# A change to a kernel

A Trainium2 kernel in raw Bass. Each change is traced through the code before it is run; then its result is given, and at the end why.

## The inputs

From the reference program:

~~~python
D_MODEL = 1024
BATCH = 1
SEQ = 512
DEPTH = 1
CHUNK = 64
EPS = 1e-6
SSD_WIDTH = D_MODEL // 2
SSD_HEAD_DIM = 64
SSD_HEADS = SSD_WIDTH // SSD_HEAD_DIM
SSD_GROUPS = 2
SSD_HEADS_PER_GROUP = SSD_HEADS // SSD_GROUPS
SSD_STATE = 128
CONV_WIDTH = 4
SSD_CONV_CH = SSD_WIDTH + 2 * SSD_GROUPS * SSD_STATE
DIFF_WIDTH = D_MODEL - SSD_WIDTH
DIFF_HEADS = 4
DIFF_VDIM = DIFF_WIDTH // DIFF_HEADS
DIFF_QKDIM = DIFF_VDIM // 2
ROPE_DIM = DIFF_QKDIM // 4
ROPE_THETA = 500000.0
Q_BLOCK = 128
QK_COLS = DIFF_HEADS * 2 * DIFF_QKDIM
SPLITS = (SSD_WIDTH,
          SSD_WIDTH + SSD_CONV_CH,
          SSD_WIDTH + SSD_CONV_CH + SSD_HEADS,
          SSD_WIDTH + SSD_CONV_CH + SSD_HEADS + QK_COLS,
          SSD_WIDTH + SSD_CONV_CH + SSD_HEADS + 2 * QK_COLS)
IN_COLS = SPLITS[-1] + DIFF_WIDTH
MIX_WIDTH = SSD_WIDTH + DIFF_WIDTH
PEER_HEADS = 8
N_KEYS = 128
N_EXPERTS = N_KEYS * N_KEYS
PEER_KEY_DIM = 256
PEER_HALF = PEER_KEY_DIM // 2
PEER_TOPK = 16
def setup_inputs(seed: int = 0) -> dict:
    key = jax.random.key(seed)
    ks = jax.random.split(key, 24)
    f32 = jnp.float32
    nrm = lambda k, shape, sc: jax.random.normal(k, shape, f32) * sc
    L = DEPTH
    dt0 = jnp.exp(jax.random.uniform(ks[5], (L, SSD_HEADS), f32) * (math.log(0.1) - math.log(0.001)) + math.log(0.001))
    return {
        'x': nrm(ks[0], (BATCH, SEQ, D_MODEL), 1.0),
        'mix_norm_w': 1.0 + nrm(ks[1], (L, D_MODEL), 0.05),
        'w_in': nrm(ks[2], (L, D_MODEL, IN_COLS), D_MODEL ** -0.5),
        'conv_w': nrm(ks[3], (L, CONV_WIDTH, SSD_CONV_CH), CONV_WIDTH ** -0.5),
        'conv_b': nrm(ks[4], (L, SSD_CONV_CH), 0.02),
        'dt_bias': dt0 + jnp.log(-jnp.expm1(-dt0)),
        'a_log': jnp.log(jax.random.uniform(ks[6], (L, SSD_HEADS), f32, 1.0, 16.0)),
        'd_skip': 1.0 + nrm(ks[7], (L, SSD_HEADS), 0.1),
        'ssd_norm_w': 1.0 + nrm(ks[8], (L, SSD_WIDTH), 0.05),
        'q_norm_w': 1.0 + nrm(ks[9], (L, DIFF_QKDIM), 0.05),
        'k_norm_w': 1.0 + nrm(ks[10], (L, DIFF_QKDIM), 0.05),
        'lambda_q1': nrm(ks[11], (L, DIFF_QKDIM), 0.1),
        'lambda_k1': nrm(ks[12], (L, DIFF_QKDIM), 0.1),
        'lambda_q2': nrm(ks[13], (L, DIFF_QKDIM), 0.1),
        'lambda_k2': nrm(ks[14], (L, DIFF_QKDIM), 0.1),
        'subln_w': 1.0 + nrm(ks[15], (L, DIFF_VDIM), 0.05),
        'w_out': nrm(ks[16], (L, MIX_WIDTH, D_MODEL), MIX_WIDTH ** -0.5),
        'ffn_norm_w': 1.0 + nrm(ks[17], (L, D_MODEL), 0.05),
        'peer_w_q': nrm(ks[18], (L, D_MODEL, PEER_HEADS * PEER_KEY_DIM), D_MODEL ** -0.5),
        'peer_sub_keys': nrm(ks[19], (L, PEER_HEADS, 2, N_KEYS, PEER_HALF), PEER_HALF ** -0.5),
        'peer_u': nrm(ks[20], (L, N_EXPERTS, D_MODEL), D_MODEL ** -0.5),
        'peer_v': nrm(ks[21], (L, N_EXPERTS, D_MODEL), 0.5),
    }
def setup_inputs(seed=0):
    import zlib
    import numpy as np
    out = dict(_drawn_inputs(seed))
    spreads = {}
    factors = {}
    for name, (base, spread) in spreads.items():
        noise = np.random.default_rng([zlib.crc32(name.encode()), seed]).standard_normal(out[name].shape)
        drawn = base * np.exp(spread * noise) if base else spread * noise
        out[name] = __import__('jax').numpy.asarray(drawn.astype(out[name].dtype))
    for name, factor in factors.items():
        out[name] = (out[name] * factor).astype(out[name].dtype)
    return out
~~~

## The kernel

This version passes the check below. Parts that the changes do not touch are left out, as marked.

~~~python
import math
import numpy as np
import concourse.bass as bass
from concourse import mybir
from contextlib import ExitStack
F32 = mybir.dt.float32
I32 = mybir.dt.int32
U32 = mybir.dt.uint32
ALU = mybir.AluOpType
ACT = mybir.ActivationFunctionType
AXX = mybir.AxisListType.X
P = 128
SEQ, DM = 512, 1024
NB = SEQ // P
KC = DM // P
HALF = 512
# ... lines 17 to 19 left out
CB = CONVC // P
# ... lines 21 to 24 left out
PH, TOPK, NKEY, NEXP = 8, 16, 128, 128 * 128
NSLOT = PH * TOPK
NEG = -3.0e38
NHALFW = 4
RING = 5
LAG = 44
MORE = 8
HB = NB // 2
HT = HB * P
UNIT = 2 * TOPK
NUNIT = HB * NSLOT // UNIT
# ... lines 36 to 38 left out
LATE = 5
# ... lines 40 to 43 left out
C_ID, C_IOTA, C_TRI, C_COS, C_SIN = 0, 128, 256, 384, 384 + NB * RD
NCONST = C_SIN + NB * RD
V_MIX, V_SSD, V_SUB, V_CW, V_CB = 0, 8, 12, 13, 13 + CB * CONVW
V_FIRST = V_CB + CB
NCOLP = V_FIRST + TOPK
COVER = (0, 2, 16), (2, 4, 8), (4, 8, 4), (8, 16, 2)
NCAND = sum((end - first) * n for first, end, n in COVER)
FIRST_OF = [sum((min(a, end) - first) * n for first, end, n in COVER if first < a) for a in range(TOPK)]
def bc(ap, axis, n):
    a = ap.unsqueeze(axis)
    shape = list(a.shape)
    shape[axis] = n
    return a.broadcast_to(shape)
# ... lines 57 to 74 left out
def work_order():
    on = lambda names, b: [(n, b) for n in names.split()]
    many = lambda name, first, end: [(name, i) for i in range(first, end)]
    stream = row_stream()
    place = [0]
    def rows(m):
        out = []
        while place[0] < len(stream) and (m or stream[place[0]][0] not in ("ru", "rv")):
            item = stream[place[0]]
            m -= item[0] in ("ru", "rv")
            out.append(item)
            place[0] += 1
        return out
# ... lines 88 to 95 left out
    def attention(first, end, after, between):
        out = on("A", first) + on("A", first + 1) + between[:1] + on("c", first) + between[1:]
        for i in range(first, end):
            ended = [i // DH - 1] if i > first and i % DH == 0 else []
            out += on("B", i)
            for b in ended:
                out += on("N", b)
            if i + 2 < end:
                out += on("A", i + 2)
            if i + 1 < end:
                out += on("c", i + 1)
            for b in ended:
                out += on("n2", b)
            then = after.get(i, [])
            out += then[:1] + on("C", i) if ended else on("C", i)
            if (i + 1) % DH == 0:
                out += on("nq", i // DH)
            out += then[1:] if ended else then
        return out
    after = {i: many("x", 9 + i, min(10 + i, 16)) for i in range(8)}
    after[4] += on("T", 0)
    after[7] += on("N n2", 1) + on("R0", 0) + on("T", 1) + many("cv", 8, 10) + on("R0", 1) + many("cv", 10, 12) + on("R1 Q", 0)
    after[7] += many("cv", 12, 14) + on("F", 0) + on("R1 Q", 1) + on("U", 0) + on("F", 1) + on("k", 2) + on("k", 3) + on("U", 1)
    o += attention(0, 8, after, on("x", 8))
    def pick(n):
        b, q = n // 4, n % 4
        return many("r", b * PH + 2 * q, b * PH + 2 * q + 2) + on("y", n)
    o += many("cv", 14, 16) + many("W", 0, 4) + many("K", 0, 2) + on("ks k1", 1) + many("W", 4, 8) + many("K", 2, 4)
    o += pick(0) + on("z", 2) + on("k2", 1) + on("S1", 2) + on("z", 3) + many("qt", 4, 6) + rows(4)
    o += on("q", 2) + on("S2", 2) + on("q", 3) + on("S3", 2) + rows(3) + on("S1", 3) + on("qs q1", 1) + rows(2)
    o += on("v", 2) + on("q2", 1) + on("v", 3) + rows(2) + on("S2", 3) + many("qt", 6, 8) + on("S3", 3) + rows(2)
    at_start = many("W", 8, 9) + rows(2)
    first, second, keys = pick(1)
    between = {9: [first], 10: [second], 12: [keys]}
    after = {}
    for i in range(8, 16):
        after[i] = many("W", i + 1, min(i + 2, 16)) + (between[i] if i in between else rows({8: 4, 11: 1, 13: 3, 14: 4, 15: 0}[i]))
        if i == 12:
            after[i] += on("T", 2)
    after[15] += on("N n2", 3) + rows(2) + on("R0", 2) + on("T", 3) + rows(4) + on("R0", 3) + rows(4) + on("R1 Q", 2)
    after[15] += rows(2) + on("F", 2) + rows(3) + on("R1 Q", 3) + on("U", 2) + many("K", 4, 6) + on("F", 3) + many("K", 6, 8) + on("U", 3) + rows(7)
# ... lines 137 to 157 stand in the diff
    o += work[w:]
    g = 0
    for k, j in enumerate(range(FIRSTJ, NKEY)):
        if g + 1 < NGRP:
            o += on("oh", g + 1)
        if k >= 3:
            o += [("gm", n) for n in range(max(0, g - 3), g) if ("gm", n) not in o]
        o += on("gl", j) + on("og", g)
        g += 1
        if k == 2:
            o += on("sel", 1)
        o += on("gw", j - 1)
        o += rows(2 + (k % 4 == 0))
    o += on("gm", NGRP - 1) + on("gw", NKEY - 1)
    left = 2 * LATE * UNIT - place_of_row()
    first, second, keys = pick(LATE)
    o += rows(left // 2) + [first] + rows(left // 4) + [second] + rows(left // 8) + [keys]
    for n in range(LATE + 1, NUNIT):
        first, second, keys = pick(n)
        o += rows(16) + [first] + rows(16) + [second] + rows(16) + [keys] + rows(16)
    o += rows(NSLOT * 2 * HB) + on("fin", 0)
    return o
def block_program(nc, x, w_in, w_out, w_q, keys_t, u, u_t, v, rows, ffn_w, cols, consts, out, away, x_kept):
    ctx = ExitStack()
    with ctx:
        def sb(name, shape, dt=F32):
            return ctx.enter_context(nc.sbuf_tensor(name, shape, dt))
        def sem(name):
            return ctx.enter_context(nc.semaphore(name))
        X = sb("X", [P, NB, DM])
        Y = sb("Y", [P, NB, DM])
        T8 = sb("T8", [P, 2, KC, HT])
        BIG = sb("BIG", [P, NKEY * HT])
        place = [0]
        first_of = {}
        def part(n, name=None):
            if name:
                first_of[name] = place[0]
            place[0] += n
            return BIG[:, place[0] - n:place[0]]
# ... lines 198 to 208 left out
        QT = part(DH * HT, "QT").rearrange("p (h n) -> p h n", h=DH)
# ... lines 210 to 224 left out
        place[0] = FREEJ * HT
        SCA0 = part(4 * HALF).rearrange("p (a n) -> p a n", a=4)
        V = part(NB * HALF, "V").rearrange("p (b n) -> p b n", b=NB)
        KT = part(DH * SEQ).rearrange("p (h n) -> p h n", h=DH)
        SCA1 = part(4 * HALF).rearrange("p (a n) -> p a n", a=4)
        SC = [SCA0, SCA1, V, KT]
        SCR = BIG[:, place[0]:]
        SCRJ = place[0] // HT
        HBUF = BIG[:, :].rearrange("p (j t) -> p j t", t=HT)
        ISELS = SCR[:, 1152:1664].rearrange("p (b j k) -> p b j k", b=HB, j=2)
        CONST = sb("CONST", [P, 2 * P])
        COLS = sb("COLS", [P, NCOLP])
        IDENT = CONST[:, C_ID:C_ID + P]
        IOTA = CONST[:, C_IOTA:C_IOTA + NKEY]
# ... lines 239 to 250 left out
        SMALL = sb("SMALL", [P, 64])
        TOPV = SMALL[:, 32:64].rearrange("p (j k) -> p j k", j=2)
# ... lines 253 to 255 left out
        RS = sb("RS", [P, 3, DH])
        NSQ = sb("NSQ", [P, NB, NG + DH])
        LAM = sb("LAM", [P, 6])
        LT = TMP[:, 0, 0:QKD]
        WC = sb("WC", [P, 8])
        G = sb("G", [P, NB, NSLOT])
        IDX = sb("IDX", [P, HB, NSLOT], I32)
        H = sb("H", [P, 2, UNIT])
# ... lines 264 to 288 stand in the diff
        ld_x = [sem(f"ld_x{i}") for i in range(NB)]
        ld_id, ld_par, ld_fw, ld_keys, ones_set = (sem(n) for n in ("ld_id", "ld_par", "ld_fw", "ld_keys", "ones_set"))
        w_full = [sem(f"w_full{i}") for i in range(NHALFW)]
        sq_done, rs_half, rs_done, y_ready, t_full, t_done = (sem(n) for n in (
            "sq_done", "rs_half", "rs_done", "y_ready", "t_full", "t_done"))
        proj_full, proj_free, fill_full, fill_done, conv_done, xc_done, halo_done = (sem(n) for n in (
            "proj_full", "proj_free", "fill_full", "fill_done", "conv_done", "xc_done", "halo_done"))
        dt_step, dt_act, da_ready = sem("dt_step"), sem("dt_act"), sem("da_ready")
        dab_ready, ssd_in, ssd_in_free, seg_full, seg_ready, seg_exp = (sem(n) for n in (
            "dab_ready", "ssd_in", "ssd_in_free", "seg_full", "seg_ready", "seg_exp"))
        m_ready, xdt_ready, y_full, yoff_full, st_full, y_free, st_ready, y_sq = (sem(n) for n in (
            "m_ready", "xdt_ready", "y_full", "yoff_full", "st_full", "y_free", "st_ready", "y_sq"))
        qk_ready, qk_sq = sem("qk_ready"), sem("qk_sq")
        ut_full, ut_done = sem("ut_full"), sem("ut_done")
        sc_full, mx_ready, exp_done, at_ready, att_full, att_done, pv_full, o_sq = (sem(n) for n in (
            "sc_full", "mx_ready", "exp_done", "at_ready", "att_full", "att_done", "pv_full", "o_sq"))
        yrs_half, yrs_done = sem("yrs_half"), sem("yrs_done")
# ... lines 306 to 311 stand in the diff
        oh_i, oh_abs, oh_ja, gb_full, gm_done, gc_done, gw_done = (sem(n) for n in (
            "oh_i", "oh_abs", "oh_ja", "gb_full", "gm_done", "gc_done", "gw_done"))
        u_in, v_in = [sem(f"u_in{i}") for i in range(NS)], [sem(f"v_in{i}") for i in range(NS)]
        hd_full, ge_done, vd_full = sem("hd_full"), sem("ge_done"), sem("vd_full")
        out_ready, stored, sc_away, sc_back = (sem(n) for n in ("out_ready", "stored", "sc_away", "sc_back"))
        x_away, x_back = sem("x_away"), sem("x_back")
        dve_seq, lam_step, lam_act = sem("dve_seq"), sem("lam_step"), sem("lam_act")
        ORDER = work_order()
        nth = lambda names: {s: i for i, s in enumerate(s for s in ORDER if s[0] in names)}
        JOB = {s: n for s, n in nth(("x", "dt", "acs", "z", "q", "k", "v", "qt")).items()}
        fills = [s for s in JOB if s[0] == "x" and s[1] >= CB]
        JOB = {s: n for n, s in enumerate(s for s in JOB if s not in fills)}
        NORMS, TURNS, ROOTS = nth(("N", "F")), nth(("T",)), nth(("q1", "k1", "N"))
        SQUARES, RES = nth(("qs", "ks")), nth(("R0", "R1"))
        ROWSEQ = nth(("ru", "rv"))
        KW, JS, done = {}, {}, [0, 0]
        for step, i in ORDER:
            if step == "gl":
                KW[i] = NTOK * done[1]
                done[0] += 1
            elif step == "gm":
                JS[i] = done[0]
# ... lines 334 to 341 stand in the diff
        rows_until = lambda step: sum(s[0] in ("ru", "rv") for s in ORDER[:POS[step]])
        FIRST_V = rows_until(("gm", NGRP - 1))
        def spaces():
            def opened(step, name, at, guard, end):
                return first_of[name] + at, rows_until(step) + RING + 1, guard, end
            tile = lambda name, at: ("gl", min(FIRSTJ, (first_of[name] + at) // HT - 1))
            early = [
# ... lines 349 to 352 left out
            for m in range(2):
                early[m].append((("r", 23), "V", m * DM, (chosen, CHOSEN[("r", 23)] + 1)))
# ... lines 355 to 359 left out
        def ring_places():
            free, found, count, last_in = list(range(RING)), [], [0] * (RING + MORE), {}
            left, now, opened = [list(sp) for sp in SPACES], [None] * MORE, {}
            for s, step in enumerate(ROWSEQ):
                for m in range(MORE):
                    if now[m] and POS[step] > POS[now[m][3]]:
# ... lines 366 to 374 left out
                at = now[k - RING][0] if k >= RING else None
                found.append((k, count[k], last_in.get(k), at, opened.pop(k, None)))
                last_in[k] = s
                if at is not None:
                    LAST_IN[(k, at)] = s
            return found
        PLACES = ring_places()
# ... lines 382 to 387 left out
        def row_place(s):
            k, _, _, at, _ = PLACES[s]
# ... lines 390 to 399 left out
        in_x = [(w_in, COL_XBC), (w_in, COL_XBC + HALF)]
        zqkv = [(w_in, COL_Z), (w_in, COL_Q), (w_in, COL_K), (w_in, COL_V)]
        wo = [(w_out, 0), (w_out, HALF)]
        wq = [(w_q, i * HALF) for i in range(4)]
# ... lines 404 to 414 left out
        def _(sp):
            for b in range(NB):
                sp.dma_start(X[:, b, :], x[b * P:(b + 1) * P, :]).then_inc(ld_x[b], 16)
                if b == 1:
                    sp.dma_start(CONST[:], consts[:, 0:2 * P]).then_inc(ld_id, 16)
            sp.dma_start(COLS[:], cols).then_inc(ld_par, 16)
            sp.dma_start(WDT.rearrange("p (c n) -> p c n", n=NH),
                         w_in[:, COL_DT:COL_DT + NH].rearrange("(c p) n -> p c n", p=P)).then_inc(ld_par, 16)
            sp.dma_start(TRIC, consts[:, 2 * P:NCONST]).then_inc(ld_par, 16)
            sp.dma_start(ROWS, rows).then_inc(ld_par, 16)
            for n, (mat, c0) in enumerate(tiles):
                if n == 2:
                    sp.wait_ge(t_full, 2 * NB)
                    sp.dma_start(KEYS, keys_t).then_inc(ld_keys, 16)
                if n == 18:
                    sp.wait_ge(st_full, NB)
                    sp.dma_start(KEYS_A, keys_t[:, PH:2 * PH, :]).then_inc(ld_keys, 16)
                if n in (8, 18):
                    sp.wait_ge(y_free, 6 if n == 8 else 12)
                    sp.dma_start(FW, ffn_w).then_inc(ld_fw, 16)
                if n == 22:
# ... lines 436 to 442 stand in the diff
                    s = (2 * n + half) % NHALFW
                    src = mat[half * 4 * P:(half + 1) * 4 * P, c0:c0 + HALF].rearrange("(c p) n -> p c n", p=P)
                    sp.dma_start(W[:, s, :].rearrange("p (c n) -> p c n", n=HALF), src).then_inc(w_full[s], 16)
            sp.wait_ge(y_ready, y_count(2, NB - 1))
            sp.dma_start(x_kept, X[:, HB:NB, :].rearrange("p b n -> p (b n)")).then_inc(x_away, 16)
            for j in range(NKEY):
                if j == 2:
                    sp.wait_ge(ks_full, 16)
                if j >= NS:
                    sp.wait_ge(hd_full, j - NS + 1)
                sp.dma_start(STREAM[j % NS], u_t[j]).then_inc(u_in[j % NS], 16)
# ... lines 454 to 465 stand in the diff
                        sp.dma_start(X[:, HB:NB, :].rearrange("p b n -> p (b n)"), x_kept).then_inc(x_back, 16)
                    sp.wait_ge(vd_full, j - NS + 1)
                sp.dma_start(STREAM[j % NS], v_j[j]).then_inc(v_in[j % NS], 16)
            for b in range(HB):
                sp.wait_ge(used, ROWSEQ[("rv", (b + 1) * NSLOT - 1)] + 1)
                sp.dma_start(out[b * P:(b + 1) * P, :], X[:, b, :]).then_inc(stored, 16)
            for b in range(HB, NB):
                sp.wait_ge(out_ready, b - HB + 1)
                sp.dma_start(out[b * P:(b + 1) * P, :], X[:, b, :]).then_inc(stored, 16)
            sp.wait_ge(stored, 16 * NB)
        @block.tensor
        def _(pe):
# ... lines 478 to 483 left out
            def transpose_block(kind, b):
                pe.wait_ge(y_ready, y_count(kind, b))
                for c in range(2):
                    if kind == 0:
                        j = t_count(kind, b) + c
# ... lines 489 to 491 left out
                    elif kind == 1:
                        bank = bank_01(c, t_done, t_count(kind, b) + c + 1)
                    else:
                        bank = bank_01(c, ut_done, 2 * b + c + 1)
                    for i in range(4):
                        last = nc.tensor.transpose(bank[:, i * P:(i + 1) * P],
                                                   Y[:, b, (4 * c + i) * P:(4 * c + i + 1) * P], IDENT)
                    last.then_inc(ut_full if kind == 2 else t_full, 1)
# ... lines 500 to 611 left out
            for step, i in ORDER:
# ... lines 613 to 695 left out
                elif step == "gl":
                    if i == 0:
                        pe.wait_ge(ks_done, 16)
                        pe.wait_ge(y_ready, y_count(1, NB - 1))
                        pe.wait_ge(att_done, 16)
                    pe.wait_ge(u_in[i % NS], 16 * (i // NS + 1))
# ... lines 702 to 709 left out
                    last.then_inc(hd_full, 1)
# ... lines 711 to 744 left out
            pe.wait_ge(ge_done, NKEY)
            pe.wait_ge(gw_done, len(WEIGHED))
            for j in range(3, NKEY):
                pe.wait_ge(v_in[j % NS], 16 * (j // NS + 1))
# ... lines 749 to 752 left out
        def _(act):
            act.wait_ge(ones_set, 1)
            nc.scalar.activation(RS[:, 0, 0:1], ONES[:, 0:1], ACT.Sqrt)
            for b in (0, 2, 3):
                act.wait_ge(ld_x[b], 16)
                nc.scalar.activation(Y[:, b, :], X[:, b, :], ACT.Square, accum_out=SS[:, b:b + 1]).then_inc(sq_done, 1)
# ... lines 759 to 769 left out
            for step, i in ORDER:
# ... lines 771 to 778 left out
                elif step == "cv":
                    act.wait_ge(conv_done, i + 1)
                    nc.scalar.activation(XC[:, i % CB, :], XC[:, i % CB, :], ACT.Silu,
                                         bias=COLS[:, V_CB + i % CB:V_CB + i % CB + 1]).then_inc(xc_done, 1)
# ... lines 783 to 836 left out
                elif step == "qt":
                    half, dst, b = i // 4, (QT, KT)[(i // 2 + i // 4) % 2], i % 2
                    at = (b if dst is QT else 2 * half + b) * P
                    drain_bank(dst[:, :, at:at + P], view=lambda t: t[:, :].rearrange("p (h n) -> p h n", n=P))
# ... lines 841 to 884 left out
                elif step == "K":
                    act.wait_ge(ks_full, i + 1)
                    nc.scalar.activation(SC[i // 8 * 2 + i % 2][:, i % 8 // 2, :], PS[i % 2][:, :], ACT.Copy)\
                        .then_inc(ks_done, 1)
                elif step == "e":
                    b, q = i // 4, i % 4
                    g = G[:, b, q * UNIT:(q + 1) * UNIT] if b < HB else G[:, b, :]
                    act.wait_ge(g_raw, RAW[i] + 1)
# ... lines 893 to 896 left out
                elif step == "gl":
                    act.wait_ge(hd_full, i + 1)
# ... lines 899 to 906 left out
                elif step == "gm" and JS[i] < NKEY:
                    if i == 0:
                        act.wait_ge(chosen, 2 * PH + 2 * LATE)
                        act.wait_ge(sc_away, 16)
                        act.wait_ge(idx_ready, LATE)
                        act.wait_ge(selt_done, 2 * HB)
# ... lines 913 to 941 left out
        def _(dve):
            seq = [0]
            def link(ins):
                seq[0] += 1
                ins.then_inc(dve_seq, 1)
                dve.wait_ge(dve_seq, seq[0])
            tt, ts, stt = nc.vector.tensor_tensor, nc.vector.tensor_scalar, nc.vector.scalar_tensor_tensor
# ... lines 949 to 951 left out
            def evacuate_transposes(kind, b):
                for c in range(2):
# ... lines 954 to 957 left out
                    if kind == 0:
                        w = COLS[:, V_MIX + 4 * c:V_MIX + 4 * c + 4]
                        tt(dst, src, bc(w, 2, P), ALU.mult).then_inc(t_done, 1)
                    else:
                        tt(dst, src, bc(WC[:, 4 * c:4 * c + 4], 2, P), ALU.mult).then_inc(t_done, 1)
# ... lines 963 to 967 left out
            for half in range(2):
# ... lines 969 to 972 left out
                for b in (2 * half, 2 * half + 1):
                    ts(Y[:, b, :], X[:, b, :], SS[:, b:b + 1], None, ALU.mult).then_inc(y_ready, 1)
# ... lines 975 to 987 left out
            ts(DTS[:, 2], DTS[:, 1], 1.0, None, ALU.add).then_inc(dt_step, 1)
# ... lines 989 to 997 left out
            stt(DA[:, :, :], DT[:, :, :], -1.0, bc(AH[:, :], 1, NB), ALU.mult, ALU.mult).then_inc(da_ready, 1)
            for i in range(2):
# ... lines 1000 to 1002 left out
                nc.vector.reduce_sum(LAM[:, i:i + 1], LT, AXX).then_inc(lam_step, 1)
# ... lines 1004 to 1029 left out
            def norm_and_rotate(src, col, root, first, half):
                nw = ROWS[:, col:col + QKD]
                dve.wait_ge(yrs_done, root + 1)
                for b in range(2):
# ... lines 1034 to 1046 left out
                    dve.wait_ge(qk_ready, first + b + 1)
            def ssd_first(b):
# ... lines 1049 to 1051 left out
                nc.vector.tensor_copy(DAB[:, :, :], bc(DA[:, b, :], 2, P)).then_inc(dab_ready, 1)
# ... lines 1053 to 1060 left out
                tt(CBM[:, :, :], PS[1][:, NG * P:2 * NG * P].rearrange("p (g n) -> p g n", n=P),
                   bc(TRI, 1, NG), ALU.mult).then_inc(ssd_in_free, 1)
                dve.wait_ge(ssd_in_free, 3 * b + 3)
                tt(hd3(XDT), hd3(XS), bc(DT[:, b, :], 2, HD), ALU.mult).then_inc(xdt_ready, 1)
                dve.wait_ge(xdt_ready, 2 * b + 1)
                dve.wait_ge(dt_act, 6)
                tt(hd3(XDTE), hd3(XDT), bc(DTE[:, b, :], 2, HD), ALU.mult).then_inc(xdt_ready, 1)
                for g in range(NG):
                    dve.wait_ge(seg_exp, NG * b + g + 1)
                    m = SEG[:, g, :].rearrange("p (h n) -> p h n", n=P)
                    tt(m, m, bc(CBM[:, g, :], 1, HPG), ALU.mult).then_inc(m_ready, 1)
            def ssd_second(b):
                y = Y[:, b, 0:SSDW]
                link(tt(hd3(y), hd3(XS), bc(ROWS[:, R_D:R_D + NH], 2, HD), ALU.mult))
# ... lines 1075 to 1077 left out
                if b:
                    dve.wait_ge(yoff_full, b)
                    link(tt(hd3(TMP[:, 0, :]), hd3(PS[2][:, :]), bc(EACS[:, b, :], 2, HD), ALU.mult))
# ... lines 1081 to 1084 left out
            def ssd_third(b):
                dve.wait_ge(st_full, b + 1)
                link(tt(hd3(ST), hd3(ST), bc(CD[:, b, :], 2, HD), ALU.mult))
                tt(ST, ST, PS[1][:, :], ALU.add).then_inc(st_ready, 1)
                dve.wait_ge(st_ready, b + 1)
                y = Y[:, b, 0:SSDW]
                dve.wait_ge(proj_free, drained("z", b))
                tt(y, y, Z[:, b % 2, :], ALU.mult).then_inc(y_free, 1)
            def top16(rows):
                for vals, values, places in rows:
                    last = nc.vector.max(values[:, 0:8], vals)
                link(last)
                for vals, values, places in rows:
                    nc.vector.max_index(places[:, 0:8], values[:, 0:8], vals)
                for vals, values, places in rows:
                    last = nc.vector.match_replace(vals, values[:, 0:8], vals, NEG)
                link(last)
                for vals, values, places in rows:
                    last = nc.vector.max(values[:, 8:16], vals)
                link(last)
                for vals, values, places in rows:
                    last = nc.vector.max_index(places[:, 8:16], values[:, 8:16], vals)
# ... lines 1107 to 1120 stand in the diff
                    cand = CAND[:, FIRST_OF[first]:FIRST_OF[first] + (end - first) * n]
# ... lines 1122 to 1133 stand in the diff
                for m, (first, _, c) in enumerate(COVER[1:]):
                    ts(PAB[:, m, :], pos, FIRST_OF[first], c, ALU.is_lt, ALU.mult)
                nc.vector.tensor_copy(PABF[:, 0, :], pos)
                nc.vector.tensor_copy(STEP[:, :, 0:1], TOPI[:, :, 0, 0:1])
                link(nc.vector.tensor_copy(TOPIF[:, :, :, :], TOPI[:, :, :, :]))
# ... lines 1139 to 1159 stand in the diff
                link(nc.vector.reciprocal(SMALL[:, at:at + n], SMALL[:, at:at + n]))
                return tt(g3, g3, bc(SMALL[:, at:at + n], 2, TOPK), ALU.mult)
            def onehots(g):
                if g >= 2:
                    dve.wait_ge(gb_full, g - 1)
                if g % (NGRP // HB) == 0:
                    dve.wait_ge(selt_done, 4 if g else 2)
                if g == 0:
                    dve.wait_ge(x_away, 16)
                t0 = g * NTOK
                for k in range(ACT_FROM[g % 2]):
                    ts(ONEHOT[:, g % 2, 1, k, :], IOTA, KT3[:, 1, t0 + k:t0 + k + 1], KT3[:, 2, t0 + k:t0 + k + 1],
                       ALU.is_equal, ALU.mult)
                tt(ONEHOT[:, g % 2, 0, :, :], bc(IOTA, 1, NTOK), bc(KT3[:, 0, t0:t0 + NTOK], 2, NKEY),
                   ALU.is_equal).then_inc(oh_i, 1)
            for step, i in ORDER:
# ... lines 1176 to 1182 left out
                elif step == "ea":
                    dve.wait_ge(proj_free, drained("acs", 0))
                    tt(DTE[:, :, :], ACS[:, :, NH:2 * NH], ACS[:, :, 0:NH], ALU.subtract).then_inc(dt_step, 1)
# ... lines 1186 to 1199 left out
                elif step == "A":
# ... lines 1201 to 1206 left out
                    ts(NMX[:, i % 2, :], MX[:, i % 2, :], -(QKD ** -0.5), None, ALU.mult).then_inc(mx_ready, 1)
# ... lines 1208 to 1224 left out
                elif step == "n2":
                    dve.wait_ge(yrs_done, ROOTS[("N", i)] + 1)
                    link(tt(RS[:, 1, :], RS[:, 0, :], NSQ[:, i, NG:], ALU.mult))
                    y3 = Y[:, i, 0:SSDW].rearrange("p (g d) -> p g d", g=NG)
                    tt(y3, y3, bc(NSQ[:, i, 0:NG], 2, 256), ALU.mult)
                    tt(Y[:, i, SSDW:DM].rearrange("p (h d) -> p h d", d=VD),
                       PS[2][:, :].rearrange("p (h d) -> p h d", d=VD), bc(RS[:, 1, :], 2, VD),
# ... lines 1232 to 1235 left out
                elif step in ("R0", "R1"):
                    c0 = int(step[1])
                    dve.wait_ge(res_full, RES[(step, i)] + 1)
                    xb = X[:, i, c0 * HALF:(c0 + 1) * HALF]
                    tt(xb, xb, PS[RES[(step, i)] % 2][:, :], ALU.add).then_inc(res_free, 1)
                elif step == "F":
                    dve.wait_ge(sq_done, NB + i)
                    inverse_mean(SS[:, i:i + 1], SS[:, i:i + 1], DM).then_inc(rs_half, 1)
                    dve.wait_ge(rs_done, 3 + i)
                    dve.wait_ge(ld_fw, 16 * (i // 2 + 1))
# ... lines 1246 to 1251 stand in the diff
                    dve.wait_ge(g_exp, EXPS[("e", 4 * i + 3)] + 1)
                    softmax_of(G[:, i, :], PH, 8).then_inc(sel_ready, 1)
                    dve.wait_ge(sel_ready, i - HB + 1)
                elif step in ("ru", "rv"):
                    s, n = ROWSEQ[(step, i)], i // UNIT
                    k, fill = PLACES[s][0:2]
                    row = row_place(s)
                    dve.wait_ge(row_in[k], 16 * fill)
                    if step == "ru":
                        acc = H[:, n % 2, i % UNIT:i % UNIT + 1]
                        stt(row, row, 1.0, Y[:, n // 4, :], ALU.mult, ALU.mult, accum_out=acc).then_inc(used, 1)
                    else:
                        xb = X[:, n // 4, :]
                        if i:
                            dve.wait_ge(used, ROWSEQ[("rv", i - 1)] + 1)
                        stt(xb, row, HG[:, n % 2, i % UNIT:i % UNIT + 1], xb, ALU.mult, ALU.add).then_inc(used, 1)
                elif step == "H":
                    dve.wait_ge(used, ROWSEQ[("ru", (i + 1) * UNIT - 1)] + 1)
                    nc.vector.tensor_copy(HG[:, i % 2, :], H[:, i % 2, :]).then_inc(h_ready, 1)
                elif step == "w":
                    g = G[:, i // 4, i % 4 * UNIT:(i % 4 + 1) * UNIT]
# ... lines 1273 to 1276 left out
                elif step == "oh":
# ... lines 1278 to 1287 left out
                elif step == "fin":
                    dve.wait_ge(vd_full, NKEY)
                    dve.wait_ge(x_back, 16)
                    dve.wait_ge(used, len(ROWSEQ))
                    for t in range(HB):
                        for n in range(2):
                            xb = X[:, HB + t, n * HALF:(n + 1) * HALF]
# ... lines 1295 to 1297 left out
        def _(pool):
            ROWS_IN_ORDER = list(ROWSEQ)
            def fetch(s):
                kind, i = ROWS_IN_ORDER[s]
                if kind == "ru" and i % UNIT == 0:
                    pool.wait_ge(idx_ready, i // UNIT + 1)
                b, c = i // NSLOT, i % NSLOT
                k, fill, last_user, _, guard = PLACES[s]
                if last_user is not None:
                    pool.wait_ge(used, last_user + 1)
                if guard:
# ... lines 1309 to 1315 stand in the diff
    from concourse.bass_utils import run_bass_kernel_spmd as run
    f = {k: np.asarray(a) for k, a in inputs.items()}
    vec = lambda name: f[name].reshape(-1)
    rows = np.concatenate([vec(n) for n in ("dt_bias", "a_log", "d_skip", "q_norm_w", "k_norm_w",
                                            "lambda_q1", "lambda_k1", "lambda_q2", "lambda_k2")])
    cols = np.concatenate([
        vec("mix_norm_w").reshape(8, P).T, vec("ssd_norm_w").reshape(4, P).T, vec("subln_w").reshape(1, P).T,
        f["conv_w"][0].T.reshape(CB, P, CONVW).transpose(1, 0, 2).reshape(P, CB * CONVW),
        vec("conv_b").reshape(CB, P).T, np.broadcast_to(np.array(FIRST_OF, np.float32), (P, TOPK))], axis=1)
# ... lines 1325 to 1327 left out
    consts = np.concatenate([np.eye(P, dtype=np.float32),
                             np.broadcast_to(np.arange(NKEY, dtype=np.float32), (P, NKEY)),
                             np.triu(np.ones((P, P), np.float32)), table(np.cos(ang)), table(np.sin(ang))], axis=1)
    arrays = {
        "x": f["x"][0], "w_in": f["w_in"][0], "w_out": f["w_out"][0], "w_q": f["peer_w_q"][0],
        "keys_t": f["peer_sub_keys"][0].reshape(2 * PH, NKEY, P).transpose(2, 0, 1),
        "u": f["peer_u"][0],
        "u_t": f["peer_u"][0].reshape(NKEY, NKEY, KC, P).transpose(1, 3, 2, 0).reshape(NKEY, P, DM),
        "v": f["peer_v"][0], "rows": np.broadcast_to(rows, (P, NROW)),
        "ffn_w": np.broadcast_to(vec("ffn_norm_w"), (P, DM)), "cols": cols, "consts": consts,
    }
    arrays = {k: np.ascontiguousarray(a) for k, a in arrays.items()}
# ... lines 1340 to 1346 stand in the diff
~~~

## The check

Each version is built for the chip and then run in the instruction-level simulator with its race detector on. The run must end, and the outputs must be finite and agree with the reference within bounds. A version can fail by a data race, a semaphore race, a deadlock, NaN or inf, wrong values, a read of memory that it has not written, or a refusal by the build. The simulator fills memory that was never written with NaN and refuses most reads of bytes that still belong to an earlier tile.

## Change 1, to the kernel above

~~~diff
--- before.py
+++ after.py
@@ -137,21 +137,24 @@
     o += attention(8, 16, after, at_start)
     o += many("W", 16, 20) + many("K", 8, 10) + pick(2) + rows(7) + many("W", 20, 24) + many("K", 10, 12)
     o += rows(12) + many("W", 24, 28) + many("K", 12, 14) + pick(3) + rows(9) + many("W", 28, 32) + many("K", 14, 16)
-    cost = {"r": 6.2, "y": 5.0, "ru": 1.31, "rv": 1.29, "e": 0.0, "hg": 0.0, "H": 0.2, "w": 0.6, "ws": 1.0, "sel": 0.0, "oh": 1.0}
+    cost = {"r": 4.9, "ya": 2.7, "yb": 2.5, "y": 1.3, "ru": 1.22, "rv": 1.25, "e": 0.0, "hg": 0.0, "H": 0.2, "w": 0.6, "ws": 1.0, "sel": 0.0, "oh": 1.0}
     work = []
-    for n in (8, 9, 10, 11, 12, 13, 14, 15, 4):
-        first, second, keys = pick(n)
-        work += [first] + rows(3) + (on("oh", 0) if n == 4 else []) + [second] + rows(3) + [keys] + rows(2 + n % 2)
+    for n in (9, 11, 13, 15):
+        for q, item in enumerate(many("r", 4 * (n // 2), 4 * (n // 2) + 4)):
+            work += [item] + rows(3 + (q == 0))
+            if (n, q) == (13, 1):
+                work += on("ws", 2)
+        work += on("ya", n) + rows(4) + on("yb", n) + rows(4) + on("y", n)
         if n in (11, 15):
             work += on("e", n)
-        if n in (12, 4):
-            work += on("ws", 2 + (n == 4))
-        if n == 14:
+        if n == 13:
             work += on("sel", 0)
+    first, second, keys = pick(4)
+    work += [first] + rows(4) + on("oh", 0) + [second] + rows(3) + [keys] + rows(1) + on("ws", 3)
     spent, w = 0.0, 0
     for j in range(FIRSTJ):
         o += on("gl", j)
-        while w < len(work) and spent < 4.1 * (j + 1):
+        while w < len(work) and spent < 3.44 * (j + 1) - 8:
             o.append(work[w])
             spent += cost[work[w][0]]
             w += 1
@@ -264,25 +267,28 @@
         HG = sb("HG", [P, 2, UNIT])
         KT3 = sb("KT3", [P, 4, HT])
         SQ = KT3[:, :, :].rearrange("p (b a) n -> p b (a n)", b=2)
-        PICK = SCR[:, 0:1152], KT3[:, :, :].rearrange("p a n -> p (a n)")
         SC_BACK = T8[:, 1].rearrange("p c n -> p (c n)").rearrange("p (a n) -> p a n", a=4)
-        def pick_space(late):
-            m = PICK[late]
-            at = 512 if late else 608
-            part = lambda first, n: m[:, at + first:at + first + n]
-            return (m[:, 0:HALF], m[:, at - 96:at - 96 + NCAND], part(0, 64).rearrange("p (j k) -> p j k", j=2),
-                    part(64, 32).rearrange("p (h k) -> p h k", k=TOPK),
-                    part(96, 64).rearrange("p (h j k) -> p h j k", j=2, k=TOPK),
-                    part(160, 64).rearrange("p (j k) -> p j k", j=2),
-                    part(224, 32).bitcast(U32).rearrange("p (h k) -> p h k", k=TOPK),
-                    part(256, 64).bitcast(U32).rearrange("p (h j k) -> p h j k", j=2, k=TOPK),
-                    part(320, 160).bitcast(U32).rearrange("p (j k) -> p j k", j=5),
-                    part(480, 32).rearrange("p (h k) -> p h k", k=TOPK))
+        def pick_space(kind):
+            nh = 4 if kind == 2 else 2
+            m, place = (KT3[:, :, :].rearrange("p a n -> p (a n)") if kind == 1 else SCR[:, 0:1152]), [0]
+            def part(n):
+                place[0] += n
+                return m[:, place[0] - n:place[0]]
+            oh = Y[:, NB - 1, :] if kind == 2 else part(HALF)
+            cand = oh[:, 416:416 + NCAND] if kind == 1 else part(NCAND)
+            return (oh, cand, part(64 * (kind < 2)).rearrange("p (j k) -> p j k", j=2),
+                    part(nh * TOPK).rearrange("p (h k) -> p h k", k=TOPK),
+                    part(2 * nh * TOPK).rearrange("p (h j k) -> p h j k", j=2, k=TOPK),
+                    part(2 * nh * TOPK).rearrange("p (j k) -> p j k", j=2),
+                    part(nh * TOPK).bitcast(U32).rearrange("p (h k) -> p h k", k=TOPK),
+                    part(2 * nh * TOPK).bitcast(U32).rearrange("p (h j k) -> p h j k", j=2, k=TOPK),
+                    part(5 * nh * TOPK).bitcast(U32).rearrange("p (j k) -> p j k", j=5),
+                    part(nh * TOPK).rearrange("p (h k) -> p h k", k=TOPK))
         KEYS_A = Q2F[:, 0:PH * NKEY].rearrange("p (a n) -> p a n", n=NKEY)
         KEYS = Y[:, HB:NB, :].rearrange("p b (a n) -> p (b a) n", n=NKEY)
         ONEHOT = X[:, HB:NB, :].rearrange("p q (a i k) -> p q a i k", a=2, i=NTOK)
         STREAM = [T8[:, 0, 0:4, :].rearrange("p c n -> p (c n)"), T8[:, 0, 4:8, :].rearrange("p c n -> p (c n)"),
-                  Y[:, HB, :], Y[:, HB + 1, :]]
+                  Y[:, HB, :]]
         NS = len(STREAM)
         BANKS = ctx.enter_context(nc.psum_tensor("BANKS", [P, 8, HALF], F32))
         PS = [BANKS[:, i, :] for i in range(8)]
@@ -306,6 +312,7 @@
         res_full, res_free = sem("res_full"), sem("res_free")
         q2_full, q2_done, ks_full, ks_done = (sem(n) for n in ("q2_full", "q2_done", "ks_full", "ks_done"))
         chosen, g_raw, g_exp, idx_ready = (sem(n) for n in ("chosen", "g_raw", "g_exp", "idx_ready"))
+        oh_compared, oh_weighed = sem("oh_compared"), sem("oh_weighed")
         used, h_ready, gelu_done = sem("used"), sem("h_ready"), sem("gelu_done")
         row_in = [sem(f"row_in{i}") for i in range(RING + MORE)]
         sel_ready, selt_full, selt_done = sem("sel_ready"), sem("selt_full"), sem("selt_done")
@@ -334,8 +341,8 @@
                 done[1] += 1
         WEIGHED = {j: n for n, j in enumerate(j for j in range(NKEY) if KW[j])}
         COPIED = {g: n for n, g in enumerate(g for g in range(NGRP) if JS[g] < NKEY)}
-        late = lambda n: int(n >= LATE and n < NUNIT)
-        CHOSEN = nth(("r",))
+        kind_of = lambda n: 2 if n >= NUNIT else int(n >= LATE)
+        CHOSEN, FOURS = nth(("r",)), nth(("ya",))
         EXPS = nth(("e",))
         RAW = {n: m for m, n in enumerate(n for step, n in ORDER if step == "y" and ("e", n) in EXPS)}
         POS = {s: i for i, s in enumerate(ORDER)}
@@ -436,7 +443,7 @@
                     sp.wait_ge(ut_full, 2 * NB)
                     sp.dma_start(KEYS, keys_t).then_inc(ld_keys, 16)
                     sp.wait_ge(ks_done, 8)
-                    sp.dma_start(away, SCA1.rearrange("p a n -> p (a n)")).then_inc(sc_away, 16)
+                    sp.dma_start(away, SCA1[:, 1:4, :].rearrange("p a n -> p (a n)")).then_inc(sc_away, 16)
                 if n >= 2:
                     sp.wait_ge(*products_of[n - 2])
                 for half in range(2):
@@ -454,12 +461,12 @@
             v_j = v.rearrange("(i j) n -> j i n", j=NKEY)
             for j in range(NKEY):
                 if j < NS:
-                    sp.wait_ge(hd_full, NKEY - NS + j + 1)
+                    sp.wait_ge(hd_full, NKEY - (NKEY - 1 - j) % NS)
                 else:
                     if j == NS:
                         sp.wait_ge(hd_full, NKEY)
                         sp.wait_ge(sc_away, 16)
-                        sp.dma_start(SC_BACK.rearrange("p a n -> p (a n)"), away).then_inc(sc_back, 16)
+                        sp.dma_start(SC_BACK[:, 1:4, :].rearrange("p a n -> p (a n)"), away).then_inc(sc_back, 16)
                     if j == 2 * NS:
                         sp.wait_ge(gb_full, NGRP)
                         sp.wait_ge(x_away, 16)
@@ -1107,14 +1114,14 @@
                 return last
             def choose(b, h):
                 n = b * (PH // 2) + h // 2
-                _, CAND, _, TOPS, _, _, POS, TOPI, _, _ = pick_space(late(n))
-                if late(n):
+                _, CAND, _, TOPS, _, _, POS, TOPI, _, _ = pick_space(kind_of(n))
+                if kind_of(n) == 1:
                     dve.wait_ge(sc_back, 16)
                 elif b == 1:
                     dve.wait_ge(sc_away, 16)
                 dve.wait_ge(ks_done, b // 2 * 8 + h // 2 * 2 + b % 2 + 1)
-                sc = (SC_BACK if late(n) else SC[b]).rearrange("p a (i n) -> p (a i) n", n=NKEY)
-                top16([(sc[:, 2 * h + j, :], TOPV[:, j, :], TOPI[:, h % 2, j, :]) for j in range(2)])\
+                sc = (SC_BACK if kind_of(n) == 1 else SC[b]).rearrange("p a (i n) -> p (a i) n", n=NKEY)
+                top16([(sc[:, 2 * h + j, :], TOPV[:, j, :], TOPI[:, h % POS.shape[1], j, :]) for j in range(2)])\
                     .then_inc(chosen, 1)
                 dve.wait_ge(chosen, CHOSEN[("r", b * PH + h)] + 1)
                 for first, end, n in COVER:
@@ -1122,12 +1129,15 @@
                     last = tt(cand.rearrange("p (a c) -> p a c", c=n), bc(TOPV[:, 0, first:end], 2, n),
                               bc(TOPV[:, 1, 0:n], 1, end - first), ALU.add)
                 link(last)
-                link(top16([(CAND, TOPS[:, h % 2, :], POS[:, h % 2, :])]))
+                h %= POS.shape[1]
+                link(top16([(CAND, TOPS[:, h, :], POS[:, h, :])]))
             def keys_of_choice(n):
                 b, q = n // 4, n % 4
-                OH, _, ISELU, TOPS, TOPIF, PABF, POS, TOPI, PAB, STEP = pick_space(late(n))
-                g = G[:, b, q * UNIT:(q + 1) * UNIT].rearrange("p (h k) -> p h k", k=TOPK)
-                last = tt(g, TOPS[:, :, :], TOPS[:, :, 0:1].broadcast_to([P, 2, TOPK]), ALU.subtract)
+                OH, _, ISELU, TOPS, TOPIF, PABF, POS, TOPI, PAB, STEP = pick_space(kind_of(n))
+                nh = POS.shape[1]
+                to = slice((q + 1) * UNIT - nh * TOPK, (q + 1) * UNIT)
+                g = G[:, b, to].rearrange("p (h k) -> p h k", k=TOPK)
+                last = tt(g, TOPS[:, :, :], TOPS[:, :, 0:1].broadcast_to([P, nh, TOPK]), ALU.subtract)
                 if n in RAW:
                     last.then_inc(g_raw, 1)
                 pos = POS[:, :, :].rearrange("p h k -> p (h k)")
@@ -1139,21 +1149,58 @@
                 tt(STEP[:, :, 1:TOPK], TOPIF[:, :, 0, 1:TOPK], TOPIF[:, :, 0, 0:TOPK - 1], ALU.subtract)
                 tt(PAB[:, 0, :], PAB[:, 0, :], PAB[:, 1, :], ALU.bitwise_or)
                 link(ts(PAB[:, 2, :], PAB[:, 2, :], 1, None, ALU.bitwise_or))
-                isel = ISELU if b < HB else ISELS[:, b - HB, :, q * UNIT:(q + 1) * UNIT]
+                isel = ISELU if b < HB else ISELS[:, b - HB, :, to]
                 oh = OH.rearrange("p (k c) -> p k c", c=TOPK)
-                o4 = OH.rearrange("p (h k c) -> p h k c", h=2, c=TOPK)
+                o4 = OH.rearrange("p (h k c) -> p h k c", h=nh, c=TOPK)
                 tt(PAB[:, 3, :], PAB[:, 0, :], PAB[:, 2, :], ALU.bitwise_or)
-                link(tt(oh, bc(PABF[:, 0, :], 2, TOPK), bc(COLS[:, V_FIRST:V_FIRST + TOPK], 1, UNIT), ALU.is_ge))
+                link(tt(oh, bc(PABF[:, 0, :], 2, TOPK), bc(COLS[:, V_FIRST:V_FIRST + TOPK], 1, nh * TOPK), ALU.is_ge))
                 tt(PAB[:, 4, :], pos, PAB[:, 3, :], ALU.bitwise_and)
                 link(tt(o4, o4, bc(STEP[:, :, :], 2, TOPK), ALU.mult))
                 nc.vector.tensor_copy(PABF[:, 1, :], PAB[:, 4, :])
                 link(nc.vector.reduce_sum(isel[:, 0, :], oh, AXX))
-                link(tt(oh, bc(IOTA[:, 0:TOPK], 1, UNIT), bc(PABF[:, 1, :], 2, TOPK), ALU.is_equal))
+                link(tt(oh, bc(IOTA[:, 0:TOPK], 1, nh * TOPK), bc(PABF[:, 1, :], 2, TOPK), ALU.is_equal))
                 link(tt(o4, o4, bc(TOPIF[:, :, 1, :], 2, TOPK), ALU.mult))
                 link(nc.vector.reduce_sum(isel[:, 1, :], oh, AXX))
                 if b < HB:
                     stt(IDX[:, b, q * UNIT:(q + 1) * UNIT], isel[:, 0, :], float(NKEY), isel[:, 1, :],
                         ALU.mult, ALU.add).then_inc(idx_ready, 1)
+            def keys_of_four(step, n):
+                b, q = n // 4, n % 4
+                OH, _, _, TOPS, TOPIF, PABF, POS, TOPI, PAB, STEP = pick_space(kind_of(n))
+                nh = POS.shape[1]
+                to = slice((q + 1) * UNIT - nh * TOPK, (q + 1) * UNIT)
+                isel = ISELS[:, b - HB, :, to]
+                oh = OH.rearrange("p (k c) -> p k c", c=TOPK)
+                o4 = OH.rearrange("p (h k c) -> p h k c", h=nh, c=TOPK)
+                done = 2 * FOURS[("ya", n)]
+                if step == "ya":
+                    g = G[:, b, to].rearrange("p (h k) -> p h k", k=TOPK)
+                    last = tt(g, TOPS[:, :, :], TOPS[:, :, 0:1].broadcast_to([P, nh, TOPK]), ALU.subtract)
+                    if n in RAW:
+                        last.then_inc(g_raw, 1)
+                    pos = POS[:, :, :].rearrange("p h k -> p (h k)")
+                    for m, (first, _, c) in enumerate(COVER[1:]):
+                        ts(PAB[:, m, :], pos, FIRST_OF[first], c, ALU.is_lt, ALU.mult)
+                    nc.vector.tensor_copy(PABF[:, 0, :], pos)
+                    nc.vector.tensor_copy(STEP[:, :, 0:1], TOPI[:, :, 0, 0:1])
+                    link(nc.vector.tensor_copy(TOPIF[:, :, :, :], TOPI[:, :, :, :]))
+                    tt(STEP[:, :, 1:TOPK], TOPIF[:, :, 0, 1:TOPK], TOPIF[:, :, 0, 0:TOPK - 1], ALU.subtract)
+                    tt(PAB[:, 0, :], PAB[:, 0, :], PAB[:, 1, :], ALU.bitwise_or)
+                    link(ts(PAB[:, 2, :], PAB[:, 2, :], 1, None, ALU.bitwise_or))
+                    dve.wait_ge(ks_done, 16)
+                    link(tt(PAB[:, 3, :], PAB[:, 0, :], PAB[:, 2, :], ALU.bitwise_or))
+                    tt(PAB[:, 4, :], pos, PAB[:, 3, :], ALU.bitwise_and)
+                    tt(oh, bc(PABF[:, 0, :], 2, TOPK), bc(COLS[:, V_FIRST:V_FIRST + TOPK], 1, nh * TOPK), ALU.is_ge)\
+                        .then_inc(oh_compared, 1)
+                elif step == "yb":
+                    dve.wait_ge(oh_weighed, done + 1)
+                    nc.vector.tensor_copy(PABF[:, 1, :], PAB[:, 4, :])
+                    link(nc.vector.reduce_sum(isel[:, 0, :], oh, AXX))
+                    tt(oh, bc(IOTA[:, 0:TOPK], 1, nh * TOPK), bc(PABF[:, 1, :], 2, TOPK), ALU.is_equal)\
+                        .then_inc(oh_compared, 1)
+                else:
+                    dve.wait_ge(oh_weighed, done + 2)
+                    link(nc.vector.reduce_sum(isel[:, 1, :], oh, AXX))
             def softmax_of(g, n, at):
                 g3 = g.rearrange("p (h k) -> p h k", k=TOPK)
                 link(nc.vector.reduce_sum(SMALL[:, at:at + n], g3, AXX))
@@ -1246,6 +1293,8 @@
                     stt(Y[:, i, :], X[:, i, :], SS[:, i:i + 1], FW, ALU.mult, ALU.mult).then_inc(y_ready, 1)
                 elif step == "r":
                     choose(i // PH, i % PH)
+                elif step in ("ya", "yb") or step == "y" and i >= NUNIT:
+                    keys_of_four(step, i)
                 elif step == "y":
                     keys_of_choice(i)
                 elif step == "ws":
@@ -1309,7 +1358,20 @@
                     pool.wait_ge(*guard)
                 pool.indirect_dma_start(row_place(s), None, u if kind == "ru" else v,
                                         bass.IndirectOffsetOnAxis(IDX[:, b, c:c + 1], 0)).then_inc(row_in[k], 16)
-            for s in range(len(ROWSEQ)):
+            s = 0
+            for step, i in ORDER:
+                if step not in ("ya", "yb"):
+                    continue
+                while PLACES[s][2] is None or PLACES[s][2] < rows_until((step, i)):
+                    fetch(s)
+                    s += 1
+                OH, _, _, _, TOPIF, _, _, _, _, STEP = pick_space(2)
+                o4 = OH.rearrange("p (h k c) -> p h k c", h=4, c=TOPK)
+                n = 2 * FOURS[("ya", i)] + (step == "yb")
+                pool.wait_ge(oh_compared, n + 1)
+                nc.gpsimd.tensor_tensor(o4, o4, bc(STEP[:, :, :] if step == "ya" else TOPIF[:, :, 1, :], 2, TOPK),
+                                        ALU.mult).then_inc(oh_weighed, 1)
+            for s in range(s, len(ROWSEQ)):
                 fetch(s)
 def kernel(**inputs):
     import concourse.bacc as bacc
@@ -1340,7 +1402,7 @@
     nc = bacc.Bacc("TRN2", target_bir_lowering=False, num_devices=1)
     args = [nc.dram_tensor(k, a.shape, F32, kind="ExternalInput").ap() for k, a in arrays.items()]
     args.append(nc.dram_tensor("out", (SEQ, DM), F32, kind="ExternalOutput").ap())
-    args += [nc.dram_tensor(k, (P, 4 * HALF), F32, kind="Internal").ap() for k in ("away", "x_kept")]
+    args += [nc.dram_tensor(k, (P, n * HALF), F32, kind="Internal").ap() for k, n in (("away", 3), ("x_kept", 4))]
     block_program(nc, *args)
     r = run(nc, [arrays], core_ids=[0])
     return r.results[0]["out"].reshape(1, SEQ, DM)
~~~

### Trace

1. The hunks, in the diff's order.
   - `work_order`: new `cost`, units 8 to 15 taken four heads at a time as `ya`, `yb`, `y` for n = 9, 11, 13, 15, then `pick(4)`, with a new pacing test.
   - `pick_space(kind)`: new offsets in `SCR`. Kind 2 puts `OH` in `Y[:, NB - 1, :]`. `STREAM` drops to three slots, so NS = 3.
   - New semaphores `oh_compared`, `oh_weighed`; `kind_of`, `FOURS`.
   - SP: `away` holds `SCA1[:, 1:4]`; new `hd_full` wait for the first v loads; `SC_BACK[:, 1:4]`.
   - `choose`, `keys_of_choice` take nh from `POS.shape[1]`; `keys_of_four` is new.
   - DVE dispatch; Pool interleaves fetches with two multiplies per four heads; the DRAM shape of `away`.

2. Do the pick spaces fit? NCAND is 2·16 + 2·8 + 4·4 + 8·2 = 80.
   - Kind 0: 512+80+64+32+64+64+32+64+160+32 = 1104 of 1152.
   - Kind 1: 512 (cand inside at 416..496), then 512 more = 1024, which is 4·HT exactly.
   - Kind 2: 80+0+64+128+128+64+128+320+64 = 976. `OH` is 4·16·16 = 1024 = DM.
   - `ISELS` starts at 1152 and stays clear. The kind 2 `ISELU` is an empty slice, never used in an instruction. The printed lines show no rule on an empty view, so a small doubt remains there.

3. Do the heads and units match? `many("r", 4*(n//2), +4)` gives 16..19 for n = 9, 20..23 for 11, 24..27 for 13, 28..31 for 15. `to` is 0:64 for q = 1 and 64:128 for q = 3. `TOPI[:, h % 4]` covers four slots. `CHOSEN` still has 26 entries before `gm` 0, which waits for 2·8+2·5 = 26. All heads are covered once.

4. Does `e` 11 see a complete `G[:, 2, :]`? `g_raw` now rises at `ya` 11 on the second subtraction. The first was in `ya` 9, with linked DVE instructions in between. `RAW` is ordered by `y`, and no other counted unit falls between `ya` 11 and `y` 11. `ws` 2 stands after `e` 11, `ws` 3 after `e` 15, and `sel` 0 after `ws` 2. Closed.

5. Who owns `Y[:, 3]` when `OH` is first written? It held half of `KEYS`, read by the K matmuls. `dve.wait_ge(ks_done, 16)` stands before the `is_ge` write, and each `ks_done` comes from ACT after `ks_full`. The u stream no longer has that buffer as a slot. `ru` reads only `Y[:, n // 4]` with n < 8, so blocks 0 and 1. Of the printed users, none remains.

6. Handshake for `OH`. `ya`: DVE writes `OH`, `oh_compared` = 1. Pool waits 1, multiplies by `STEP`, `oh_weighed` = 1. `yb`: DVE waits 1, sums with a link, rewrites `OH`, `oh_compared` = 2. Pool waits 2, multiplies by `TOPIF`, `oh_weighed` = 2. `y` waits 2 and sums with a link. For n = 15, done = 6: the values are 7 and 8. Each count has one incrementer.
   - `STEP` and `TOPIF` are written before links that precede the compare. `PAB[:, 4]` is written between a link and the compare; `yb` reads it only after `oh_weighed`, which Pool raises after the compare.
   - The next group's `ya` rewrites `TOPIF` only after `y` waited for the second multiply. Closed.

7. Is the Pool operand legal? All operands are fp32 in SBUF, `o4` has three free dims, `STEP` and `TOPIF` are broadcast in the middle one. The Trainium skill's GPSIMD page allows elementwise `tensor_tensor` and bars PSUM. Each core handles its own partitions, so the warning about consecutive Pool instructions across cores does not apply.

8. Can Pool stop before a fetch that DVE needs? The loop fetches while the last user is None or below R = `rows_until` of the step. It stops at s whose last user is at least R, so s > R, and every row before the step is fetched. Each `used` wait there is for a row that DVE issues earlier.

9. Could a prefetched row wait on a guard that DVE meets only after the step? With at most 5+8 places, s stays below about R+13. For the V space guarded by `r` 23, rows from `yb` 9 to `r` 23 are 4+4+3+3 = 14, so it opens at R+14+6 = R+20. It is out of reach.
   - `idx_ready`: printed rows come to 77 before `work`, then 21 per group, so `yb` 15 stands at about 157. Prefetch reaches about 170. A ru of unit 4 needs `idx_ready` 5, yet unit 4 is likely far above 200. Units 0 to 3 were picked beforehand. The other guards are left out.

10. The NS = 3 stream. Last u tiles by slot: slot 0 has 126, slot 1 has 127, slot 2 has 125. The new wait gives 128−127%3 = 127 for j = 0, 128−126%3 = 128 for j = 1, and 128−125%3 = 126 for j = 2. All three are exact. u load 2 into `Y[:, HB]` still follows `ks_full` 16. At j = 3 the wait is `hd_full` 128, then `SC_BACK` over `T8[:, 1]`, whose gl readers are finished. At j = 6, `gb_full` NGRP comes before the return of X over `ONEHOT`.
   - PE's tail starts at `range(3, NKEY)`, so j = 0..2 are consumed in left-out lines. v 3 waits for `vd_full` 1, from j = 0, whose data fits the three slots. Their exact place is not printed.

11. Is a quarter of `SCA1` wrongly dropped? Late units n = 5..7 have h = 2..7, so rows 2h+j are at least 4 and a is at least 1. Unit 4 reads `SCA1[:, 0]` in place. `away` is (P, 3·512), matching both DMAs, and `x_kept` is (P, 2048). The missing part of `SC_BACK` is never read.

12. Does the reshuffled `SCR` layout meet a pending reader? Unit 3's last reads are `ISELU` at 592..656; kind 2 writes `PAB` there only after many linked `r` instructions. Unit 4 (kind 0) follows `y` 15, after Pool's final read. `oh` 0 waits for `selt_done` 2, from `sel` 0, earlier in the order.

13. Semaphore count: two added, one u_in and one v_in removed, so no growth. `cost` has every step name in `work`.

14. Weighing: no printed line yields a fault. The riskiest access is Pool's in-place multiply on `Y[:, 3]`, closed by `ks_done` 16 and the `oh_compared` and `oh_weighed` pair. What remains is the hidden guards, the early v products and the empty view. The forecast is that the version passes.

Verdict before the run: it passes the check (chance of passing: 77 in 100).

### Result

The version passed the check.

## Why change 1 passed

A near version failed with a data race:

~~~text
RaceCondition: Single-core race (core 0)
READ(BIG) without proper synchronization with prior op WRITE(BIG) which is DVE instruction #839, but this READ is only synchronized with DVE instructions through #838.
Prior Instruction I-7829 : DVE TensorTensor wait:S[ks_done]>=16 out=[dt.uint32@BIG_set+31760:[[32768, 128], [1, 64]]] in=[dt.uint32@BIG_set+31568:[[32768, 128], [1, 64]], dt.uint32@BIG_set+31696:[[32768, 128], [1, 64]]] op=AluOpType.bitwise_or 
Current Instruction I-7830 : DVE TensorTensor out=[dt.uint32@BIG_set+31824:[[32768, 128], [1, 64]]] in=[dt.uint32@BIG_set+31376:[[32768, 128], [1, 64]], dt.uint32@BIG_set+31760:[[32768, 128], [1, 64]]] op=AluOpType.bitwise_and 
~~~

From that version to this one:

~~~diff
--- before.py
+++ after.py
@@ -1167,8 +1167,8 @@
             def keys_of_four(step, n):
                 b, q = n // 4, n % 4
-                OH, _, ISELU, TOPS, TOPIF, PABF, POS, TOPI, PAB, STEP = pick_space(kind_of(n))
+                OH, _, _, TOPS, TOPIF, PABF, POS, TOPI, PAB, STEP = pick_space(kind_of(n))
                 nh = POS.shape[1]
                 to = slice((q + 1) * UNIT - nh * TOPK, (q + 1) * UNIT)
-                isel = ISELU if b < HB else ISELS[:, b - HB, :, to]
+                isel = ISELS[:, b - HB, :, to]
                 oh = OH.rearrange("p (k c) -> p k c", c=TOPK)
                 o4 = OH.rearrange("p (h k c) -> p h k c", h=nh, c=TOPK)
@@ -1188,7 +1188,6 @@
                     tt(PAB[:, 0, :], PAB[:, 0, :], PAB[:, 1, :], ALU.bitwise_or)
                     link(ts(PAB[:, 2, :], PAB[:, 2, :], 1, None, ALU.bitwise_or))
-                    if nh == 4:
-                        dve.wait_ge(ks_done, 16)
-                    tt(PAB[:, 3, :], PAB[:, 0, :], PAB[:, 2, :], ALU.bitwise_or)
+                    dve.wait_ge(ks_done, 16)
+                    link(tt(PAB[:, 3, :], PAB[:, 0, :], PAB[:, 2, :], ALU.bitwise_or))
                     tt(PAB[:, 4, :], pos, PAB[:, 3, :], ALU.bitwise_and)
                     tt(oh, bc(PABF[:, 0, :], 2, TOPK), bc(COLS[:, V_FIRST:V_FIRST + TOPK], 1, nh * TOPK), ALU.is_ge)\
~~~

The tightest place is the end of `ya`. `PAB[:, 4, :]` is computed from `PAB[:, 3, :]` by the next DVE instruction, and the line `link(tt(PAB[:, 3, :], PAB[:, 0, :], PAB[:, 2, :], ALU.bitwise_or))` makes that read wait on `dve_seq`.

In the near version the same `tt` had no `link`. Its message names the pair: I-7829, the `bitwise_or` that waits for `ks_done` and writes `BIG_set+31760`, and I-7830, the `bitwise_and` that reads `+31760`. The read is "only synchronized with DVE instructions through #838", one short of #839. The `ks_done` wait orders against ACT, not against this write.

The rule: a read of what the same engine has just written needs a completion wait or an explicit drain. The race detector reports its breach, and the Trainium skill's VectorE page agrees that the DRAIN does not make a same-engine read-after-write safe.

In `keys_of_choice` the `or` has no link of its own, but the linked `is_ge` stands between it and the `and`. `keys_of_four` puts `is_ge` behind the `and` and lets it raise `oh_compared` in place of a link, so the `or` needs a link of its own.

The crossings to Pool hold through `oh_compared` and `oh_weighed`.

The trace in hindsight. Step 6 came nearest to the deciding line: it says `PAB[:, 4]` "is written between a link and the compare", and that link is the deciding one. It never tests the read of `PAB[:, 3]` that the link protects, nor notes that the compare had moved; step 14 called Pool's in-place multiply the riskiest access instead.

Step 9 rests partly on a guess: unit 4 "far above 200" depends on `row_stream`, which is left out and puts its first ru at row 212, and other guards are hidden. Step 10 leaves the early v products to left-out lines. The pass settles these doubts, and the empty `ISELU` view of step 2, for the build and simulator only; a chip run is not run.

To carry over. When a linked instruction is moved or reordered in a chain on VectorE, check each read of a just-written buffer for a completion wait that still stands between the two, since the moved link may have been the only one.
